# Two-layer transformer with differential attention, latent attention and product-key experts

A Trainium2 kernel in raw Bass, and a series of changes to it. Each change is traced through the code, then its result is given.

The kernel runs two layers, differential attention and then latent attention, and each is followed by an expert layer made of `norm`, `expert_choice`, `gate_matrix` and `experts`. Every stage is a `nc.Block()` in which the engines run their own instruction streams over SBUF tiles from nested `ExitStack` scopes, so later stages reuse the bytes of closed scopes. `sem(name)` enters one semaphore per name, keeps it in `sems`, and holds it open in `es` until the end. Producers attach `.then_inc` to their instructions and consumers use `wait_ge` with counts built from loop indices. Between the two layers the sync engine clears the semaphores whose names begin with `ch_`, `gm_` or `ex_`, because these functions count from zero in both layers.

## The inputs

The reference program's inputs, by name, type and shape:

~~~text
x_prompt: float32 [1, 128, 1024]
x_sample: float32 [1, 512, 1024]
cache_da_k: float32 [1, 1, 128, 16, 64]
cache_da_v: float32 [1, 1, 128, 8, 128]
cache_mla_ckv: float32 [1, 1, 128, 256]
cache_mla_kpe: float32 [1, 1, 128, 32]
c: float32 [1, 1024]
c_ctx: float32 [1024]
norm1: float32 [2, 1024]
norm2: float32 [2, 1024]
ada_w: float32 [2, 1024, 6144]
ada_b: float32 [2, 6144]
da_wq: float32 [1, 1024, 1024]
da_wk: float32 [1, 1024, 1024]
da_wv: float32 [1, 1024, 1024]
da_wo: float32 [1, 1024, 1024]
da_q_norm: float32 [1, 64]
da_k_norm: float32 [1, 64]
da_lq1: float32 [1, 64]
da_lk1: float32 [1, 64]
da_lq2: float32 [1, 64]
da_lk2: float32 [1, 64]
da_subln: float32 [1, 128]
mla_wdq: float32 [1, 1024, 512]
mla_qa_norm: float32 [1, 512]
mla_wuq: float32 [1, 512, 1536]
mla_wdkv: float32 [1, 1024, 288]
mla_kv_norm: float32 [1, 256]
mla_wukv: float32 [1, 256, 2048]
mla_q_norm: float32 [1, 96]
mla_k_norm: float32 [1, 96]
mla_wo: float32 [1, 1024, 1024]
peer_wq: float32 [2, 1024, 2048]
peer_keys: float32 [2, 8, 2, 128, 128]
peer_u: float32 [2, 16384, 1024]
peer_v: float32 [2, 16384, 1024]
~~~

## The kernel

This version passes the check below. Parts that the changes do not touch are left out, as marked.

~~~python
from contextlib import ExitStack
import numpy as np
import concourse.bass as bass
from concourse import mybir
F32 = mybir.dt.float32
F32R = mybir.dt.float32r
U32 = mybir.dt.uint32
ALU = mybir.AluOpType
ACT = mybir.ActivationFunctionType
AX = mybir.AxisListType.X
P = 128
D = 1024
DC = D // P
TS, TP, TC = 512, 128, 128
T = TS + TP
TK = T + TC
SEG = ((0, 0, TS), (1, TS, T))
EPS = 1e-6
HDA, DDA, VDA = 8, 64, 128
HM, DN, DR, DV = 16, 64, 32, 64
DQ = DN + DR
GH = HM // 2
QL, KL = 512, 256
HP, NK, TOPK = 8, 128, 16
HC = 2 * HP
NE = 2
NG = 2 * NE
GROUPS = NK // NG
TB = T // P
BT = 32
TD = 3 * P
GB = (3, 4)
GSLOTS = 6
NEG = -3.0e38
SLOTS = 3
J_ADA = (0, 12)
J_WQ, J_WK, J_WV, J_WO0 = 24, 26, 28, 30
J_PQ = (32, 44)
J_WDQ, J_WDKV, J_GROUP, J_WO1 = 36, 37, 38, 42
N_CHUNKS = 48
def mixed(nc, cst, inp, outs, g_dram, x_dram):
    es = ExitStack()
    sems = {}
    def sem(name):
        if name not in sems:
            sems[name] = es.enter_context(nc.semaphore(name))
        return sems[name]
    def sb(stack, name, shape, dt=F32):
        return stack.enter_context(nc.sbuf_tensor(name, shape, dt))
# ... lines 50 to 64 left out
    ps = es.enter_context(nc.psum_tensor("ps", [P, 8, 512], F32))
    ones, ident, rot_da, rot_mla, place = (consts[:, k, :] for k in range(5))
    def bank2(b, n=T, p=P):
        return ps[0:p, b:b + 2, :].rearrange("p a n -> p (a n)")[:, 0:n]
# ... lines 69 to 72 left out
    def chunk_in(e, j):
        e.wait_ge(sem(f"chunk_in{j % SLOTS}"), 16 * (j // SLOTS + 1))
# ... lines 75 to 81 left out
            def _(sp):
                for name, t in (("c_in", c_in), ("norms", norms), ("gains", gains), ("lam_in", lam_in),
                                ("consts", consts), ("ada_b", ada_b), ("ind", ind), ("iota", iota), ("xT", xT)):
                    sp.dma_start(t[:], inp[name]).then_inc(sem("inputs_in"), 16)
                sp.dma_start(indT[:], inp["indT"]).then_inc(sem("inputs_in"), 16)
                for j in range(SLOTS):
                    sp.dma_start(ring[:, j, :], inp["wts"][j]).then_inc(sem(f"chunk_in{j}"), 16)
                with sp.Fori(1, 24 // SLOTS) as i:
                    for s in range(SLOTS):
                        sp.wait_ge(sem("ada_mm"), i * SLOTS + (s - SLOTS + 1))
                        src = inp["wts"][bass.ds(i * SLOTS + s, 1)].rearrange("a p n -> p (a n)")
                        sp.dma_start(ring[:, s, :], src).then_inc(sem(f"chunk_in{s}"), 16)
# ... lines 94 to 113 left out
            def _(act):
                act.wait_ge(sem("inputs_in"), 160)
                act.activation(c_silu[:], c_in[:], ACT.Silu).then_inc(sem("silu"), 1)
                act.wait_ge(sem("mod_v"), 4)
                act.activation(lam[:, 0:2], lam[:, 0:2], ACT.Exp).then_inc(sem("silu"), 1)
                with act.Fori(0, 24 // SLOTS) as i:
                    for s in range(SLOTS):
                        act.wait_ge(sem("ada_mm"), i * SLOTS + (s + 1))
                        act.copy(rows[:, bass.ds((i * SLOTS + s) * 512, 512)], ps[0:2, s, :])\
                           .then_inc(sem("ada_row"), 1)
# ... lines 124 to 153 left out
            def _(act):
                for k in range(DC):
                    act.activation(sq[:, k, :], xT[:, k, :], ACT.Square).then_inc(sem(n + "sq"), 1)
                act.wait_ge(sem(n + "mm"), 1)
                act.activation(sq[:, 0, :], bank2(0), ACT.Sqrt, bias=eps[:], scale=1.0 / D).then_inc(sem(n + "sd"), 1)
                for k in range(DC):
                    for c, a, b in SEG:
                        act.wait_ge(sem(n + "v"), 1 + 2 * k + c + 1)
                        act.activation(hT[:, k, a:b], hT[:, k, a:b], ACT.Identity,
                                       bias=mod[:, l, 24 * half + k, c:c + 1])
            @block.tensor
            def _(pe):
                for k in range(DC):
                    pe.wait_ge(sem(n + "sq"), k + 1)
                    mm = product(pe, bank2(0), ones, sq[:, k, :], k == 0, k == DC - 1)
                mm.then_inc(sem(n + "mm"), 1)
            @block.vector
            def _(v):
                v.wait_ge(sem(n + "sd"), 1)
                v.reciprocal(sq[:, 1, :], sq[:, 0, :]).then_inc(sem(n + "v"), 1)
                v.wait_ge(sem(n + "v"), 1)
                for k in range(DC):
                    for c, a, b in SEG:
                        v.scalar_tensor_tensor(hT[:, k, a:b], xT[:, k, a:b],
                                               mod[:, l, 24 * half + 8 + k, c:c + 1], sq[:, 1, a:b],
                                               ALU.mult, ALU.mult).then_inc(sem(n + "v"), 1)
# ... lines 180 to 383 left out
            def _(act):
                for h in range(HDA):
                    if h >= 2:
                        act.wait_ge(sem("sub_mm"), h - 1)
                    act.activation(scr[:, 1 + h % 2, :], oT[:, h, :], ACT.Square).then_inc(sem("sub_sq"), 1)
                act.wait_ge(sem("sub_mm"), HDA)
                act.activation(scr[0:16, 0, :], bank2(0, T, 16), ACT.Sqrt, bias=eps[0:16], scale=1.0 / VDA)\
                   .then_inc(sem("sub_sd"), 1)
            @block.tensor
            def _(pe):
                for h in range(HDA):
                    pe.wait_ge(sem("sub_sq"), h + 1)
                    product(pe, bank2(0, T, 16), ind[:, 1, h, :], scr[:, 1 + h % 2, :], h == 0, h == HDA - 1)\
                        .then_inc(sem("sub_mm"), 1)
                pe.wait_ge(sem("sub_v"), 1)
                for h in range(HDA):
                    if h >= 3:
                        pe.wait_ge(sem("sub_v"), h - 1)
                    product(pe, bank2(2 + 2 * (h % 3)), indT[:, 1, h, :], scr[0:16, 3, :], True, True)\
                        .then_inc(sem("sub_bc"), 1)
            @block.vector
            def _(v):
                v.wait_ge(sem("sub_sd"), 1)
                v.reciprocal(scr[0:16, 3, :], scr[0:16, 0, :]).then_inc(sem("sub_v"), 1)
                for h in range(HDA):
                    v.wait_ge(sem("sub_bc"), h + 1)
                    v.scalar_tensor_tensor(oT[:, h, :], oT[:, h, :], gains[:, 2:3], bank2(2 + 2 * (h % 3)),
                                           ALU.mult, ALU.mult).then_inc(sem("sub_v"), 1)
# ... lines 412 to 415 left out
            def _(sp):
                read = {j0 + c: (sem(n + "mm"), 4 * (c + 1)) for c in range(2)}
                for j in nxt:
                    load_chunk(sp, ring, j, read)
            @block.tensor
            def _(pe):
                for nb in range(DC):
                    j = j0 + nb // 4
                    if nb % 4 == 0:
                        chunk_in(pe, j)
                    if nb >= 4:
                        pe.wait_ge(sem(n + "v"), 2 * (nb - 3))
                    w = ring[:, j % SLOTS, :].rearrange("p (c n) -> p c n", c=DC)
                    for c in range(DC):
                        mm = product(pe, bank2(2 * (nb % 4)), w[:, c, (nb % 4) * P:(nb % 4 + 1) * P], oT[:, c, :],
                                     c == 0, c == DC - 1)
                    mm.then_inc(sem(n + "mm"), 1)
            @block.vector
            def _(v):
                for nb in range(DC):
                    v.wait_ge(sem(n + "mm"), nb + 1)
                    for c, a, b in SEG:
                        v.scalar_tensor_tensor(xT[:, nb, a:b], bank2(2 * (nb % 4))[:, a:b], mod[:, l, 16 + nb, c:c + 1],
                                               xT[:, nb, a:b], ALU.mult, ALU.add).then_inc(sem(n + "v"), 1)
# ... lines 440 to 443 left out
            def _(sp):
                sp.dma_start(cos[:], inp["cos_mla"]).then_inc(sem("mla_in"), 16)
                sp.dma_start(sin[:], inp["sin_mla"]).then_inc(sem("mla_in"), 16)
                sp.dma_start(ckvT[:, :, T:TK], inp["cache_ckv"]).then_inc(sem("mla_in"), 16)
                sp.dma_start(kpeT[:, T:TK], inp["cache_kpe"]).then_inc(sem("mla_in"), 16)
                read = {J_WDQ: (sem("cmp_mm"), 4), J_WDKV: (sem("cmp_mm"), 7)}
                load_chunk(sp, ring, J_GROUP, read)
                load_chunk(sp, ring, J_GROUP + 1, read)
                load_chunk(sp, ring, J_GROUP + 2, read)
                sp.wait_ge(sem("cmp_v"), 2 + 4 + 2)
                sp.dma_start(outs["ckv"], ckvT[:, :, TS:T]).then_inc(sem("stored"), 16)
                sp.wait_ge(sem("cmp_a"), 2 * 6 + 1)
                sp.dma_start(outs["kpe"], kpeT[:, TS:T]).then_inc(sem("stored"), 16)
                sp.wait_ge(sem("stored"), 64)
                sp.wait_ge(sem("mla_in"), 80)
# ... lines 459 to 497 left out
            def _(v):
                s = sem("cmp_v")
                v.wait_ge(sem("cmp_sd"), 2)
                v.reciprocal(scr[:, 0, :], scr[:, 0, :]).then_inc(s, 1)
                v.reciprocal(scr[:, 3, :], scr[:, 3, :]).then_inc(s, 1)
                v.wait_ge(s, 2)
                for nb in range(2):
                    v.tensor_tensor(ckvT[:, nb, 0:T], ckvT[:, nb, 0:T], scr[:, 3, :], ALU.mult).then_inc(s, 1)
                for nb in range(4):
                    v.tensor_tensor(cqT[:, nb, :], cqT[:, nb, :], scr[:, 0, :], ALU.mult).then_inc(s, 1)
# ... lines 508 to 517 left out
            def _(sp):
                if g == 0:
                    load_chunk(sp, ring, J_GROUP + 3, {J_GROUP: (sem(n + "mm"), GH)})
                else:
                    load_chunk(sp, ring, J_WO1, {})
                    load_chunk(sp, ring, J_WO1 + 1, {J_GROUP + 2: (sem(n + "mm"), GH)})
# ... lines 524 to 645 left out
                    if w < len(items):
                        scores(w)
                    if 1 <= w <= len(items):
                        turns(w - 1)
                    if w >= 2:
                        values(w - 2)
            @block.vector
            def _(v):
                s = sem(n_ + "w")
                def maxima(w):
                    n = width(items[w][1])
                    z = small[:, 16 * (w % 2):16 * (w % 2) + 16]
                    v.wait_ge(sem(n_ + "s"), o + w + 1)
                    v.tensor_reduce(z[:, 0:1], bank2(2 * (w % 2), n), AX, ALU.max).then_inc(s, 1)
                    v.wait_ge(s, 4 * (o + w) + (1 if w == 0 else -1))
                    v.tensor_scalar(z[:, 2:3], z[:, 0:1], -scale, None, ALU.mult).then_inc(s, 1)
                def weights(w):
                    n = width(items[w][1])
                    z = small[:, 16 * (w % 2):16 * (w % 2) + 16]
                    v.wait_ge(sem(n_ + "exp"), o + w + 1)
                    v.reciprocal(z[:, 6:7], z[:, 4:5]).then_inc(s, 1)
                    v.wait_ge(s, 4 * (o + w) + (5 if w + 1 < len(items) else 3))
                    p0 = pr[:, w % 2, 0, 0:n]
                    v.tensor_scalar(p0, p0, z[:, 6:7], None, ALU.mult).then_inc(s, 1)
                maxima(0)
                for w in range(len(items)):
                    if w + 1 < len(items):
                        maxima(w + 1)
                    weights(w)
            @block.scalar
            def _(act):
                def exps(w):
                    n = width(items[w][1])
                    z = small[:, 16 * (w % 2):16 * (w % 2) + 16]
                    if w >= 2:
                        act.wait_ge(sem(n_ + "t"), o + w - 1)
                    act.wait_ge(sem(n_ + "w"), 4 * (o + w) + (2 if w == 0 else 0))
                    act.activation(pr[:, w % 2, 0, 0:n], bank2(2 * (w % 2), n), ACT.Exp, bias=z[:, 2:3],
                                   scale=scale, accum_out=z[:, 4:5]).then_inc(sem(n_ + "exp"), 1)
                def copies(w):
                    h, qb = items[w]
                    n = width(qb)
                    act.wait_ge(sem(n_ + "t"), o + w + 1)
                    if w >= 2:
                        act.wait_ge(sem(n_ + "pv"), o + w - 1)
                    act.copy(pT[:, w % 2, 0:n], bank2(4, n)).then_inc(sem(n_ + "pT"), 1)
                def results(w):
                    h, qb = items[w]
                    act.wait_ge(sem(n_ + "pv"), o + w + 1)
                    r = 64 * (h % 2)
                    act.copy(oT[r:r + 64, (g * GH + h) // 2, qb * P:(qb + 1) * P], ps[r:r + 64, 6 + w % 2, 0:P])\
                       .then_inc(sem(n_ + "o"), 1)
                for w in range(len(items) + 2):
                    if w < len(items):
                        exps(w)
                    if 1 <= w <= len(items):
                        copies(w - 1)
                    if w >= 2:
                        results(w - 2)
    def expert_choice(l, w3, pqT, keysT, selT, rows, gates, sc, s2, cand, c2, top, eq, pos):
        n_ = "ch_"
        vals = top[:, 0]
        idxu = pos[:, 0]
        idxf = top[:, 1]
        fs = top[:, 2, 0:HP]
        posu = pos[:, 1, 0:HP]
        pi, pj = top[:, 3, 0:HP], top[:, 3, HP:HC]
        sel = top[:, 4:6, 0:HP]
        PER = 5 * HC + 2 + 5 * HP + 2 + 2 + 1 + 6 + 3 + 1
        with nc.Block() as block:
            @block.sync
            def _(sp):
                chunk_in(sp, J_PQ[l])
                sp.dma_start(w3[:], inp["wts"][J_PQ[l] + 3]).then_inc(sem(f"chunk_in{J_PQ[l] % SLOTS}"), 16)
                sp.dma_start(keysT[:], inp["keysT"][l]).then_inc(sem("keys_in"), 16)
            @block.tensor
            def _(pe):
                def project(tb):
                    for c in range(4):
                        j, n = J_PQ[l] + c, 4 * tb + c
                        if tb == 0:
                            chunk_in(pe, j)
                        if n >= 3:
                            pe.wait_ge(sem(n_ + "qa"), n - 2)
                        w = (w3[:] if c == 3 else ring[:, j % SLOTS, :]).rearrange("p (c n) -> p c n", c=DC)
                        for q in range(4):
                            for dc in range(DC):
                                mm = pe.matmul(ps[:, 5 + n % 3, q * P:(q + 1) * P], w[:, dc, q * P:(q + 1) * P],
                                               hT[:, dc, tb * P:(tb + 1) * P], start=dc == 0, stop=dc == DC - 1)
                        mm.then_inc(sem(n_ + "qm"), 1)
                project(0)
                pe.wait_ge(sem("keys_in"), 16 * (l + 1))
                for tb in range(TB):
                    pe.wait_ge(sem(n_ + "qa"), 4 * (tb + 1))
                    if tb:
                        pe.wait_ge(sem(n_ + "sc"), tb)
                    for i in range(HC):
                        mm = pe.matmul(ps[:, i // 4, (i % 4) * P:(i % 4 + 1) * P], pqT[:, tb % 2, i, :],
                                       keysT[:, i, :], start=True, stop=True)
                    mm.then_inc(sem(n_ + "s"), 1)
                    if tb + 1 < TB:
                        project(tb + 1)
                    pe.wait_ge(sem(n_ + "v"), PER * (tb + 1))
                    for k in range(3):
                        src = (sel[:, 0], sel[:, 1], fs)[k].rearrange("p h k -> p (h k)")
                        mm = pe.transpose(ps[:, 4, k * P:(k + 1) * P], src, ident)
                    mm.then_inc(sem(n_ + "t"), 1)
            @block.scalar
            def _(act):
                def queries(tb):
                    for c in range(4):
                        act.wait_ge(sem(n_ + "qm"), 4 * tb + c + 1)
                        act.copy(pqT[:, tb % 2, 4 * c:4 * c + 4, :].rearrange("p c n -> p (c n)"),
                                 ps[:, 5 + (4 * tb + c) % 3, :]).then_inc(sem(n_ + "qa"), 1)
                queries(0)
                for tb in range(TB):
                    act.wait_ge(sem(n_ + "s"), tb + 1)
                    if tb:
                        act.wait_ge(sem(n_ + "free"), tb)
                    act.copy(sc[:].rearrange("p h n -> p (h n)"), ps[:, 0:4, :].rearrange("p a n -> p (a n)"))\
                       .then_inc(sem(n_ + "sc"), 1)
# ... lines 767 to 809 left out
                        v.match_replace(flat[HP + h], fs[:, h, 0:8], flat[h], NEG).then_inc(s, 1)
                    k += HP
                    done(k)
                    for h in range(HP):
                        v.max(fs[:, h, 8:16], flat[HP + h]).then_inc(s, 1)
                        v.max_index(posu[:, h, 0:8], fs[:, h, 0:8], flat[h]).then_inc(s, 1)
                    k += 2 * HP
                    done(k)
                    for h in range(HP):
                        v.max_index(posu[:, h, 8:16], fs[:, h, 8:16], flat[HP + h]).then_inc(s, 1)
                    k += HP
                    done(k)
                    v.tensor_copy(small[:, 0:HP], fs[:, :, 0]).then_inc(s, 1)
                    k += 1
                    done(k)
                    v.tensor_tensor(fs, fs, small[:, 0:HP].unsqueeze(2).to_broadcast([P, HP, 16]), ALU.subtract)\
                     .then_inc(s, 1)
                    k += 1
                    v.tensor_scalar(pos[:, 0, 0:HP], posu, 4, None, ALU.logical_shift_right).then_inc(s, 1)
                    v.tensor_scalar(pos[:, 0, HP:HC], posu, 15, None, ALU.bitwise_and).then_inc(s, 1)
                    k += 2
                    done(k)
                    v.tensor_copy(top[:, 3], pos[:, 0]).then_inc(s, 1)
                    k += 1
                    done(k)
                    for half, rank in ((0, pi), (1, pj)):
                        if half:
                            done(k)
                        v.tensor_tensor(eq[:], rank.unsqueeze(3).to_broadcast([P, HP, 16, 16]),
                                        iota[:, 0:16].unsqueeze(1).unsqueeze(1).to_broadcast([P, HP, 16, 16]),
                                        ALU.is_equal).then_inc(s, 1)
                        k += 1
                        done(k)
                        v.tensor_tensor(eq[:], eq[:], idxf[:, half:HC:2, :].unsqueeze(2).to_broadcast([P, HP, 16, 16]),
                                        ALU.mult).then_inc(s, 1)
                        k += 1
                        done(k)
                        v.tensor_reduce(sel[:, half], eq[:], AX, ALU.add).then_inc(s, 1)
                        k += 1
                    v.wait_ge(sem(n_ + "exp"), tb + 1)
                    v.tensor_reduce(small[:, HP:2 * HP], fs, AX, ALU.add).then_inc(s, 1)
                    k += 1
                    done(k)
                    v.reciprocal(small[:, 2 * HP:3 * HP], small[:, HP:2 * HP]).then_inc(s, 1)
                    k += 1
                    done(k)
                    v.tensor_tensor(fs, fs, small[:, 2 * HP:3 * HP].unsqueeze(2).to_broadcast([P, HP, 16]), ALU.mult)\
                     .then_inc(s, 1)
                    k += 1
                    assert k == PER - 1, (k, PER)
                    done(k)
                    v.tensor_copy(small[:, 60:61], small[:, 0:1]).then_inc(s, 1)
                    v.scalar_tensor_tensor(rows[:, bass.ds(tb * P, P)], sel[:, 0].rearrange("p h k -> p (h k)"), float(NK),
                                           sel[:, 1].rearrange("p h k -> p (h k)"), ALU.mult, ALU.add)
                    v.tensor_copy(gates[:, bass.ds(tb * P, P)], fs.rearrange("p h k -> p (h k)"))
                    v.wait_ge(sem(n_ + "t"), tb + 1)
                    v.tensor_copy(selT[:, :, bass.ds(tb * P, P)], ps[:, 4, 0:3 * P].rearrange("p (k t) -> p k t", k=3))\
                     .then_inc(sem(n_ + "free"), 1)
                    v.wait_ge(sem(n_ + "free"), tb + 1)
    def gate_matrix(l, selT, now, one1, one2, stage):
        n_ = "gm_"
        SUB = 16
        STEPS = TD // (4 * SUB)
        def each(e, body):
            body(0, True)
            with e.Fori(1, STEPS) as i:
                body(i, False)
        with nc.Block() as block:
            @block.vector
            def _(v):
                def step(i, first):
                    for q in range(4):
                        if not (first and q < 2):
                            v.wait_ge(sem(n_ + "mm"), i * 4 + (q - 1))
                        v.tensor_copy(now[:, q % 2], selT[:, :, bass.ds(i * (4 * SUB) + q * SUB, SUB)])\
                         .then_inc(sem(n_ + "now"), 1)
                        v.wait_ge(sem(n_ + "now"), i * 4 + (q + 1))
                        v.tensor_tensor(one1[:, q % 2], now[:, q % 2, 0, :].unsqueeze(2).to_broadcast([P, SUB, P]),
                                        iota[:].unsqueeze(1).to_broadcast([P, SUB, P]), ALU.is_equal)\
                         .then_inc(sem(n_ + "one1"), 1)
                        for t in range(SUB):
                            v.tensor_scalar(one2[:, q % 2, t, :], iota[:], now[:, q % 2, 1, t:t + 1],
                                            now[:, q % 2, 2, t:t + 1], ALU.is_equal, ALU.mult)\
                             .then_inc(sem(n_ + "one2"), 1)
                each(v, step)
            @block.tensor
            def _(pe):
                def step(i, first):
                    for q in range(4):
                        b = 4 * (q % 2)
                        pe.wait_ge(sem(n_ + "one1"), i * 4 + (q + 1))
                        pe.wait_ge(sem(n_ + "one2"), i * (4 * SUB) + (q + 1) * SUB)
                        if not (first and q < 2):
                            pe.wait_ge(sem(n_ + "g"), i * 4 + (q - 1))
                        for t in range(SUB):
                            mm = pe.matmul(ps[:, b + t // 4, (t % 4) * P:(t % 4 + 1) * P], one1[:, q % 2, t, :],
                                           one2[:, q % 2, t, :], start=True, stop=True)
                        mm.then_inc(sem(n_ + "mm"), 1)
                each(pe, step)
            @block.scalar
            def _(act):
                def step(i, first):
                    for q in range(4):
                        b = 4 * (q % 2)
                        act.wait_ge(sem(n_ + "mm"), i * 4 + (q + 1))
                        if q % 2 == 0 and not first:
                            act.wait_ge(sem(n_ + f"out{q // 2}"), i * 16)
                        src = ps[:, b:b + 4, :].rearrange("p b (t n) -> p (b t) n", t=4)\
                            .rearrange("p t (g k) -> p t g k", k=NG)
                        dst = stage[:, q // 2, :, (q % 2) * SUB:(q % 2 + 1) * SUB, :].rearrange("p g t k -> p t g k")
                        act.copy(dst, src).then_inc(sem(n_ + "g"), 1)
                each(act, step)
            @block.sync
            def _(sp):
                sp.dma_start(x_dram, xT[:]).then_inc(sem("x_away"), 16)
                with sp.Fori(0, STEPS) as i:
                    for q in range(2):
                        sp.wait_ge(sem(n_ + "g"), i * 4 + 2 * (q + 1))
                        dst = g_dram[:, :, bass.ds(i * (2 * BT) + q * BT, BT), :].rearrange("g p t k -> p g (t k)")
                        sp.dma_start(dst, stage[:, q].rearrange("p g t k -> p g (t k)")).then_inc(sem(n_ + f"out{q}"), 16)
                for q in range(2):
                    sp.wait_ge(sem(n_ + f"out{q}"), 16 * STEPS)
                sp.wait_ge(sem("x_away"), 16 * (l + 1))
    def experts(l, rows, gates, hs, ht, Us, Vs, Gt, rawu, rawv, Ws, gbuf, act4):
        n_ = "ex_"
        N = P // NE
        NI = 2 * P
        flat = hT[:].rearrange("p k n -> p (k n)")
        Yg = [flat[:, k * D:(k + 1) * D] for k in range(2)]
        Yb = [flat[:, k * D:(k + 1) * D] for k in range(2, 4)]
        free = xT[:].rearrange("p k n -> p (k n)")
        slots = [free[:, 0:2 * D], free[:, 2 * D:4 * D]] + [gbuf[:, k, :] for k in range(GSLOTS - 2)]
        Wf = ring[:, 2, 2 * TD * NG:2 * TD * NG + NE * TD].rearrange("p (k t) -> p k t", k=NE)
        Yd = [x[:, :, :].rearrange("p k n -> p (k n)")[:, 0:D] for x in (rawu, rawv)] + [ring[:, 2, 0:D]]
        def up_bank(k):
            return ps[:, 6 + k, 0:TD]
        with nc.Block() as block:
            @block.sync
            def _(sp):
                for i in range(N):
                    s = i % 2
                    if i >= 2:
                        sp.wait_ge(sem(n_ + "ul"), NE * (i - 1))
                    sp.dma_start(rawu[:, s, :], inp["u"][l, i]).then_inc(sem(n_ + f"u_in{s}"), 16)
                    if i % 2 == 0:
                        g = i // 2
                        if g >= 2:
                            sp.wait_ge(sem(n_ + "wg"), 2 * NE * (g - 1))
                        sp.dma_start(Gt[:, g % 2, :, :].rearrange("p t k -> p (t k)"),
                                     g_dram[g].rearrange("p t k -> p (t k)")).then_inc(sem(n_ + f"g_in{g % 2}"), 16)
                    if i >= 2:
                        sp.wait_ge(sem(n_ + "vl"), NE * (i - 1))
                    sp.dma_start(rawv[:, s, :], inp["v"][l, i]).then_inc(sem(n_ + f"v_in{s}"), 16)
                sp.wait_ge(sem(n_ + "acc"), NI)
                sp.dma_start(xT[:], x_dram).then_inc(sem("x_back"), 16)
            @block.gpsimd
            def _(pool):
                for m in range(NI):
                    b, j = divmod(m, P)
                    if m >= GSLOTS:
                        pool.wait_ge(sem(n_ + "acc"), m - GSLOTS + 1)
                    c = GB[b] * P + j
                    pool.indirect_dma_start(out=slots[m % GSLOTS], out_offset=None, in_=inp[f"uv{l}"],
                                            in_offset=bass.IndirectOffsetOnAxis(ap=rows[:, c:c + 1], axis=0))\
                        .then_inc(sem(f"row_in{l}{m % GSLOTS}"), 16)
            @block.tensor
            def _(pe):
                def up(i):
                    for k in range(NE):
                        pe.wait_ge(sem(n_ + "ul"), NE * i + k + 1)
                        if i >= 1:
                            pe.wait_ge(sem(n_ + "gelu"), NE * (i - 1) + k + 1)
                        for dc in range(DC):
                            for x, y in ((0, 0), (0, 1), (1, 0)):
                                mm = pe.matmul(up_bank(k), Us[x][:, k, dc * P:(dc + 1) * P], hs[y][:, dc, :],
                                               start=dc == 0 and x + y == 0, stop=dc == DC - 1 and x == 1)
                        mm.then_inc(sem(n_ + "a"), 1)
                def down(i):
                    for k in range(NE):
                        pe.wait_ge(sem(n_ + "wl"), NE * i + k + 1)
                        pe.wait_ge(sem(n_ + "vl"), NE * i + k + 1)
                        for x, y in ((0, 0), (1, 0), (0, 1)):
                            for tb in range(3):
                                for half in range(2):
                                    mm = pe.matmul(ps[:, 2 * tb + half, :], Ws[i % 2][x][:, k, tb * P:(tb + 1) * P],
                                                   Vs[y][:, k, half * 512:(half + 1) * 512],
                                                   start=i == 0 and k == 0 and x + y == 0,
                                                   stop=i == N - 1 and k == NE - 1 and y == 1)
                        mm.then_inc(sem(n_ + "y"), 1)
                for b in range(2):
                    for dc in range(DC):
                        mm = pe.transpose(ps[:, 2 * b + dc // 4, (dc % 4) * P:(dc % 4 + 1) * P],
                                          hT[:, dc, GB[b] * P:(GB[b] + 1) * P], ident)
                    mm.then_inc(sem(n_ + "ht"), 1)
                pe.wait_ge(sem(n_ + "hl"), 1)
                pe.wait_ge(sem(n_ + "htc"), 2)
                up(0)
                for i in range(N):
                    if i + 1 < N:
                        up(i + 1)
                    down(i)
                for tb in range(3):
                    pe.wait_ge(sem(n_ + "yc"), tb + 1)
                for b in range(2):
                    pe.wait_ge(sem(n_ + "ysum"), b + 1)
                for dc in range(DC):
                    if dc >= 4:
                        pe.wait_ge(sem(n_ + "x"), 2 * (dc - 3))
                    out = bank2(2 * (dc % 4))
                    for tb in range(TB):
                        src = (Yd[tb] if tb < 3 else Yb[tb - 3])[:, dc * P:(dc + 1) * P]
                        mm = pe.transpose(out[:, tb * P:(tb + 1) * P], src, ident)
                    mm.then_inc(sem(n_ + "yt"), 1)
            @block.scalar
            def _(act):
                def round_u(i, k):
                    if k == 0:
                        act.wait_ge(sem(n_ + f"u_in{i % 2}"), 16 * (i // 2 + 1))
                    if i >= 1:
                        act.wait_ge(sem(n_ + "a"), NE * (i - 1) + k + 1)
                    act.copy(Us[0][:, k, :], rawu[:, i % 2, k * D:(k + 1) * D]).then_inc(sem(n_ + "uh"), 1)
                def round_v(i, k):
                    if k == 0:
                        act.wait_ge(sem(n_ + f"v_in{i % 2}"), 16 * (i // 2 + 1))
                    if i >= 1:
# ... lines 1035 to 1069 left out
            def _(v):
# ... lines 1071 to 1089 left out
                def dots(n):
                    for m in (2 * n, 2 * n + 1):
                        v.wait_ge(sem(f"row_in{l}{m % GSLOTS}"), 16 * (m // GSLOTS + 1))
                        if m >= 4:
                            v.wait_ge(sem(n_ + "rw"), n - 1)
                        u = slots[m % GSLOTS][:, 0:D]
                        v.scalar_tensor_tensor(u, u, 1.0, ht[:, m // P, :], ALU.mult, ALU.mult,
                                               accum_out=act4[:, n % 2, m % 2:m % 2 + 1]).then_inc(sem(n_ + "dot"), 1)
                def accs(n):
# ... lines 1099 to 1103 left out
                    for m in (2 * n, 2 * n + 1):
                        y, x, w = Yg[m % 2], slots[m % GSLOTS][:, D:2 * D], act4[:, n % 2, 2 + m % 2:3 + m % 2]
                        if m % P < 2:
                            v.tensor_scalar(y, x, w, None, ALU.mult).then_inc(sem(n_ + "acc"), 1)
# ... lines 1108 to 1125 left out
                        if i + 1 < N:
                            rest_u(i + 1, k)
                        accs(2 * i + k)
                        rest_w(i, k)
                    for k in range(NE):
                        rest_v(i, k)
                v.wait_ge(sem("x_back"), 16 * (l + 1))
                for dc in range(DC):
                    v.wait_ge(sem(n_ + "yt"), dc + 1)
                    for c, a, b in SEG:
                        v.scalar_tensor_tensor(xT[:, dc, a:b], bank2(2 * (dc % 4))[:, a:b], mod[:, l, 40 + dc, c:c + 1],
                                               xT[:, dc, a:b], ALU.mult, ALU.add).then_inc(sem(n_ + "x"), 1)
    def expert_layer(l):
        with ExitStack() as st:
            rows, gates = sb(st, f"rows{l}", [P, T], U32), sb(st, f"gates{l}", [P, T])
            with ExitStack() as s1:
                selT = sb(s1, f"selT{l}", [P, 3, T])
                with ExitStack() as s2:
                    with ExitStack() as s3:
                        norm(l, 1, sb(s3, f"sq{l}", [P, DC, T]))
                    pqT = sb(s2, f"pqT{l}", [P, 2, HC, P])
                    with ExitStack() as s3:
                        expert_choice(l, sb(s3, f"w3{l}", [P, 4096]), pqT, sb(s3, f"keysT{l}", [P, HC, NK]), selT, rows, gates,
                                      sb(s3, f"sc{l}", [P, HC, NK]),
                                      sb(s3, f"s2{l}", [P, HC, NK]), sb(s3, f"cand{l}", [P, HP, 16, 16]),
                                      sb(s3, f"c2{l}", [P, HP, 16, 16]), sb(s3, f"top{l}", [P, 6, HC, 16]),
                                      sb(s3, f"eq{l}", [P, HP, 16, 16]), sb(s3, f"pos{l}", [P, 2, HC, 16], U32))
                with ExitStack() as s2:
                    gate_matrix(l, selT, sb(s2, f"now{l}", [P, 2, 3, 16]), sb(s2, f"one1{l}", [P, 2, 16, P]),
                                sb(s2, f"one2{l}", [P, 2, 16, P]), sb(s2, f"stage{l}", [P, 2, GROUPS, BT, NG]))
            def pair(name, shape):
                return [sb(st, f"{name}{l}{part}", shape, F32R) for part in "hl"]
            experts(l, rows, gates, pair("h", [P, DC, TD]), sb(st, f"ht{l}", [P, 2, D]), pair("U", [P, NE, D]),
                    pair("V", [P, NE, D]), ring[:, 2, 0:2 * TD * NG].rearrange("p (s t k) -> p s t k", s=2, t=TD),
                    ring[:, 0, :].rearrange("p (s n) -> p s n", s=2), ring[:, 1, :].rearrange("p (s n) -> p s n", s=2),
                    [pair("W0", [P, NE, TD]), pair("W1", [P, NE, TD])], sb(st, f"gbuf{l}", [P, GSLOTS - 2, 2 * D]),
                    sb(st, f"act4{l}", [P, 2, 4]))
    with es:
        with ExitStack() as st:
            indT = sb(st, "indT_da", [16, 2, 8, P])
            with ExitStack() as s2:
                modulation(ring, sb(s2, "rows", [2, 24 * 512]), sb(s2, "lam_in", [P, 4, DDA]), indT)
            kT = sb(st, "kT", [P, HDA, TK])
            norm(0, 0, kT[:, :, 0:T])
            qT = sb(st, "qT", [P, HDA, T])
            V = sb(st, "V", [P, 6, HDA * VDA])
            with ExitStack() as s2:
                cos, sin = sb(s2, "cos_da", [P, T]), sb(s2, "sin_da", [P, T])
                diff_qkv(ring, indT, qT, kT, V, cos, sin, sb(s2, "scr_da", [P, 6, T]))
            with ExitStack() as s2:
                diff_attention(qT, kT, V, hT, sb(s2, "pr_da", [P, 2, 2, T]), sb(s2, "pT_da", [P, 2, T]))
            diff_subnorm(indT, hT, kT[:, 0:4, 0:T])
            out_product(0, ring, hT, J_WO0, range(J_PQ[0], J_PQ[0] + 3))
        expert_layer(0)
        with ExitStack() as st:
            indT = sb(st, "indT_mla", [16, 2, 8, P])
            with nc.Block() as block:
                @block.sync
                def _(sp):
                    for name in sorted(sems):
                        if name.startswith(("ch_", "gm_", "ex_")):
                            sp.sem_clear(sems[name])
                    sp.dma_start(indT[:], inp["indT"]).then_inc(sem("mla_in"), 16)
                    for j in range(J_WDQ, J_WDQ + 2):
                        load_chunk(sp, ring, j, {})
            with ExitStack() as s2:
                norm(1, 0, sb(s2, "sq_mla", [P, DC, T]))
            cqT = sb(st, "cqT", [P, 4, T])
            ckvT = sb(st, "ckvT", [P, 2, TK])
            kpeT = sb(st, "kpeT", [DR, TK])
            cos, sin = sb(st, "cos_mla", [P, TK]), sb(st, "sin_mla", [P, TK])
            with ExitStack() as s2:
                mla_compress(ring, cqT, ckvT, kpeT, cos, sin, sb(s2, "scr_c", [P, 4, T]))
            qT, kT = sb(st, "qTm", [P, GH, T]), sb(st, "kTm", [P, GH, TK])
            V = sb(st, "Vm", [P, 6, GH * DV])
            for g in range(2):
                with ExitStack() as s2:
                    mla_heads(g, ring, indT, cqT, ckvT, kpeT, qT, kT, V, cos, sin, sb(s2, f"scr_m{g}", [16, 4, TK]),
                              sb(s2, f"xk{g}", [P, 2, TK]))
                with ExitStack() as s2:
                    mla_attention(g, qT, kT, V, hT, sb(s2, f"pr_m{g}", [P, 2, 1, T]), sb(s2, f"pT_m{g}", [P, 2, T]))
            out_product(1, ring, hT, J_WO1, range(J_PQ[1], J_PQ[1] + 3))
        expert_layer(1)
        with nc.Block() as block:
            @block.sync
            def _(sp):
                sp.dma_start(outs["y"], xT[:]).then_inc(sem("stored"), 16)
                sp.wait_ge(sem("stored"), 80)
LAM_INIT = 0.8 - 0.6 * float(np.exp(-0.3 * 0))
OUTS = {"y": (P, DC, T), "da_k": (P, HDA, TP), "da_v": (TP, HDA * VDA), "ckv": (P, 2, TP), "kpe": (DR, TP)}
def rope_tables():
    f = np.float32
    row = np.repeat(np.arange(TS // 64, dtype=f), 64)
    col = np.tile(np.arange(64, dtype=f), TS // 64)
    out = []
    for rows, width, first, d in ((64, T, 0, 64), (DQ, TK, DN, DR)):
        cos, sin = np.ones((rows, width), f), np.zeros((rows, width), f)
        h = d // 2
        inv = (f(1.0) / (f(10000.0) ** (np.arange(0, h, 2, dtype=f) / f(h)))).astype(f)
        for j in range(d):
            pos = row if j < h else col
            ang = (pos * inv[(j % h) % (h // 2)]).astype(f)
            cos[first + j, :TS], sin[first + j, :TS] = np.cos(ang), np.sin(ang)
        out.append((cos, sin))
    (c0, s0), (c1, s1) = out
    pad = lambda a: np.concatenate([a, np.zeros((P - DQ, TK), f)])
    return np.tile(c0, (2, 1)), np.tile(s0, (2, 1)), pad(c1), pad(s1)
def turn(first, d, n=P):
    m = np.zeros((n, n), np.float32)
    q = d // 4
    for j in range(d):
        a = first + j
        if (j // q) % 2 == 0:
            m[a + q, a] = -1.0
        else:
            m[a - q, a] = 1.0
    return m
def chunked(w, cols=512):
    K, N = w.shape
    a = np.asarray(w).reshape(K // P, P, N // cols, cols).transpose(2, 1, 0, 3).reshape(N // cols, P, (K // P) * cols)
    return np.pad(a, ((0, 0), (0, 0), (0, 4096 - a.shape[2])))
def kernel(**inputs):
# ... lines 1248 to 1267 left out
    gains[:, 0], gains[:, 1] = np.tile(a["da_q_norm"][0], 2), np.tile(a["da_k_norm"][0], 2)
# ... lines 1269 to 1316 left out
    inp = {k: nc.dram_tensor("in_" + k, arrays["in_" + k].shape, F32, kind="ExternalInput").ap() for k in sent}
    outs = {k: nc.dram_tensor("out_" + k, s, F32, kind="ExternalOutput").ap() for k, s in OUTS.items()}
    g_dram = nc.dram_tensor("gates", (GROUPS, P, TD, NG), F32, kind="Internal").ap()
    x_dram = nc.dram_tensor("x_away", (P, DC, T), F32, kind="Internal").ap()
# ... lines 1321 to 1329 left out
~~~

## The check

Each version is built for the chip and then run in the instruction-level simulator with its race detector on. The run must end, and the outputs must be finite and agree with the reference within bounds. A version can fail by a data race (a PSUM bank conflict among them), a semaphore race, a deadlock, NaN or inf, wrong values, a read of memory that it has not written, or a refusal by the build. The simulator fills memory that was never written with NaN and refuses most reads of bytes that still belong to an earlier tile.

## Change 1, to the kernel above

~~~diff
--- before.py
+++ after.py
@@ -867,7 +867,7 @@
                      .then_inc(sem(n_ + "free"), 1)
                     v.wait_ge(sem(n_ + "free"), tb + 1)
     def gate_matrix(l, selT, now, one1, one2, stage):
-        n_ = "gm_"
+        n_ = f"gm{l}_"
         SUB = 16
         STEPS = TD // (4 * SUB)
         def each(e, body):
@@ -1183,7 +1183,7 @@
                 @block.sync
                 def _(sp):
                     for name in sorted(sems):
-                        if name.startswith(("ch_", "gm_", "ex_")):
+                        if name.startswith("ex_"):
                             sp.sem_clear(sems[name])
                     sp.dma_start(indT[:], inp["indT"]).then_inc(sem("mla_in"), 16)
                     for j in range(J_WDQ, J_WDQ + 2):
~~~

The change gives `gate_matrix` semaphores a per-layer prefix, `gm{l}_`, and narrows the clearing between the layers to names beginning with `ex_`. Two things are to be checked: whether every `gm{l}_` semaphore starts at zero and the semaphores in use fit the chip's supply, and whether the `ch_` counts that `expert_choice(1)` finds at entry match the counts its waits assume.

`gate_matrix` asks for seven names after `n_`: `now`, `one1`, `one2`, `mm`, `g`, `out0` and `out1`. With `gm{l}_` in front, layer 1 asks `sem` for names not yet in `sems`, so seven unused semaphores are entered, and `es` holds all of them open. The printed names, counting each open prefix once per call, come to about 110, and seven are added; a NeuronCore has 256, of which some are reserved. This place holds.

`expert_choice` still uses `ch_` in both layers, and `name.startswith("ex_")` skips those names. With `TB` = 5, layer 0 leaves `ch_s` and `ch_sc` at 5, `ch_qm` and `ch_qa` at 20, and `ch_v` at 5 × 137 = 685. The same code finishes layer 0 from zero, so no `ch_` wait asks for more than these totals, and in layer 1 every one is open at entry.

A filled `sc` is announced by `ch_sc`, raised by `act.copy(sc[:]...`, and ACT has the four copies of `queries(0)` ahead of it. DVE, whose `ch_free` lets ACT refill `sc`, is its reader; its reading lines are left out, but no `ch_` count can hold them back meanwhile. Layer 1's `sc` is read before any score is written, in bytes left by earlier tiles.

Verdict: it reads memory that it has not written, or goes out of bounds.

Result: the version read memory that it had not written, or went out of bounds.

~~~text
RuntimeError: Attempt to read data for sbuf tensor sc1 (id: 89) accessed memory that's potentially conflicting with
  - U0l (line 49, 
~~~

## Change 2, to the kernel above

~~~diff
--- before.py
+++ after.py
@@ -703,7 +703,7 @@
                     if w >= 2:
                         results(w - 2)
     def expert_choice(l, w3, pqT, keysT, selT, rows, gates, sc, s2, cand, c2, top, eq, pos):
-        n_ = "ch_"
+        n_ = f"ch{l}_"
         vals = top[:, 0]
         idxu = pos[:, 0]
         idxf = top[:, 1]
@@ -867,7 +867,7 @@
                      .then_inc(sem(n_ + "free"), 1)
                     v.wait_ge(sem(n_ + "free"), tb + 1)
     def gate_matrix(l, selT, now, one1, one2, stage):
-        n_ = "gm_"
+        n_ = f"gm{l}_"
         SUB = 16
         STEPS = TD // (4 * SUB)
         def each(e, body):
@@ -1183,7 +1183,7 @@
                 @block.sync
                 def _(sp):
                     for name in sorted(sems):
-                        if name.startswith(("ch_", "gm_", "ex_")):
+                        if name.startswith("ex_"):
                             sp.sem_clear(sems[name])
                     sp.dma_start(indT[:], inp["indT"]).then_inc(sem("mla_in"), 16)
                     for j in range(J_WDQ, J_WDQ + 2):
~~~

The change gives the semaphores of `expert_choice` and `gate_matrix` per-layer prefixes, `ch{l}_` and `gm{l}_`, and narrows the clearing between the layers to names beginning with `ex_`. Two things are to be checked: whether every wait of the second layer in these functions counts from a semaphore that starts at zero, and whether the semaphores now created fit the chip's supply.

`sem` enters a semaphore only for a name missing from `sems`, and `es` keeps each one to the end. Layer 0 raises `ch0_` and `gm0_` names; layer 1 asks for `ch1_` and `gm1_` names, which are entered then with nothing counted on them. The waits restart with their loop indices: `pe.wait_ge(sem(n_ + "v"), PER * (tb + 1))` first asks for 137, what one block adds to `ch1_v`, and the PE's waits on `gm1_one1` run from 1 to 24 over six trips of four. `keys_in` and `x_away`, which carry on across layers, are awaited at `16 * (l + 1)`. The `ex_` names are still shared and still cleared. So every wait in the two functions counts from its true start.

The printed lines of `expert_choice` use eight names after `n_` (`qm`, `qa`, `s`, `sc`, `v`, `t`, `exp`, `free`) and `gate_matrix` seven, so the change adds 15. The printed names came to about 110, counting each open prefix once per call. The overview page of the Trainium skill gives 256 semaphores per NeuronCore, of which some are reserved, and about 125 is likely within the rest.

Verdict: it passes the check.

Result: the version passed the check.

## Change 3, to the kernel above

~~~diff
--- before.py
+++ after.py
@@ -703,7 +703,7 @@
                     if w >= 2:
                         results(w - 2)
     def expert_choice(l, w3, pqT, keysT, selT, rows, gates, sc, s2, cand, c2, top, eq, pos):
-        n_ = "ch_"
+        n_ = f"ch{l}_"
         vals = top[:, 0]
         idxu = pos[:, 0]
         idxf = top[:, 1]
~~~

The change gives the semaphores of `expert_choice` a per-layer prefix, `ch{l}_`, and leaves the list of cleared prefixes as it was. Two things are to be checked: whether each layer's `ch{l}_` waits count from zero given which names the prefix test `"ch_"` matches, and whether the semaphores created over the whole kernel fit the chip's supply.

The names are now `ch0_qm`, `ch1_qm` and so on, and their third character is a digit. The test `"ch_"` therefore matches none of them, nor `chunk_in0`, whose third character is `u`; the `gm_` and `ex_` names still match and are cleared. The `ch1_` names are first asked for in layer 1, when `sem` enters them with no count. Their waits start from there: `act.wait_ge(sem(n_ + "s"), tb + 1)` runs 1 to 5 against five increments, `queries` asks for `ch1_qm` from 1 to 20 against twenty, and the PE asks for `ch1_v` in steps of `PER` = 137, what a block adds. `chunk_in` must keep its running total, because `chunk_in` waits for `16 * (j // SLOTS + 1)`, and it does. Every layer counts from zero.

The printed lines of `expert_choice` use eight names after `n_`: `qm`, `qa`, `s`, `sc`, `v`, `t`, `exp` and `free`. One set per layer adds eight. The printed names elsewhere, counting each open prefix once per call, bring the sum to under 120, against the 256 on the core, of which some are reserved.

Verdict: it passes the check.

Result: the version passed the check.
